# A change to a kernel

A Trainium2 kernel in raw Bass. Each change is traced through the code before it is run; then its result is given, and at the end why.

## The inputs

From the reference program:

~~~python
D_MODEL = 1024
BATCH = 1
SEQ = 256
DEPTH = 1
DEC_BATCH = 8
DEC_SEQ = 4
PAST_LEN = 2048
PAGE_SIZE = 128
D_MIX = D_MODEL
D_CONV = D_MIX // 2
D_POOL = D_MIX - D_CONV
CONV_HEADS = 8
CONV_W = 3
POOL_WINDOWS = (2, 4, 8, 16)
N_POOL_GROUPS = len(POOL_WINDOWS)
POOL_GROUP = D_POOL // N_POOL_GROUPS
POOL_BUF = max(POOL_WINDOWS) - 1
D_IN = 3 * D_CONV + D_POOL
N_EXPERTS = 32
TOP_K = 4
D_FF = D_MODEL
SWIGLU_LIMIT = 7.0
SWIGLU_ALPHA = 1.702
EPS = 1e-5
kernel_name = "hymba_conv_pool_moe_step"
_drawn_inputs = setup_inputs
def setup_inputs(seed: int = 0) -> dict:
    key = jax.random.key(seed)
    ks = jax.random.split(key, 20)
    f = jnp.float32
    n = lambda k, s, sc: jax.random.normal(k, s, f) * sc
    return {
        "x_prompt": n(ks[0], (BATCH, SEQ, D_MODEL), 1.0),
        "x_sample": n(ks[1], (DEC_BATCH, DEC_SEQ, D_MODEL), 1.0),
        "state_conv": n(ks[2], (DEPTH, DEC_BATCH, CONV_W - 1, D_CONV), 1.0),
        "state_pool": n(ks[3], (DEPTH, DEC_BATCH, POOL_BUF, D_POOL), 1.0),
        "norm_mix_g": 1.0 + n(ks[4], (DEPTH, D_MODEL), 0.01),
        "w_in": n(ks[5], (DEPTH, D_MODEL, D_IN), D_MODEL ** -0.5),
        "conv_w": n(ks[6], (DEPTH, CONV_W, D_CONV), CONV_W ** -0.5),
        "pool_w": n(ks[7], (DEPTH, N_POOL_GROUPS, POOL_GROUP, POOL_GROUP), POOL_GROUP ** -0.5),
        "pool_scale": 1.0 + n(ks[8], (DEPTH, D_POOL), 0.1),
        "w_out": n(ks[9], (DEPTH, D_MIX, D_MODEL), D_MIX ** -0.5),
        "norm_ffn_g": 1.0 + n(ks[10], (DEPTH, D_MODEL), 0.01),
        "router_w": n(ks[11], (DEPTH, D_MODEL, N_EXPERTS), D_MODEL ** -0.5),
        "router_b": n(ks[12], (DEPTH, N_EXPERTS), 0.01),
        "exp_w1": n(ks[13], (DEPTH, N_EXPERTS, D_MODEL, 2 * D_FF), D_MODEL ** -0.5),
        "exp_b1": n(ks[14], (DEPTH, N_EXPERTS, 2 * D_FF), 0.01),
        "exp_w2": n(ks[15], (DEPTH, N_EXPERTS, D_FF, D_MODEL), D_FF ** -0.5),
        "exp_b2": n(ks[16], (DEPTH, N_EXPERTS, D_MODEL), 0.01),
        "final_norm_g": 1.0 + n(ks[17], (D_MODEL,), 0.01),
    }
def setup_inputs(seed=0):
    import zlib
    import numpy as np
    out = dict(_drawn_inputs(seed))
    spreads = {}
    factors = {'router_b': 2.938, 'exp_b1': 8.0, 'exp_b2': 8.0, 'final_norm_g': 5.725}
    for name, (base, spread) in spreads.items():
        noise = np.random.default_rng([zlib.crc32(name.encode()), seed]).standard_normal(out[name].shape)
        drawn = base * np.exp(spread * noise) if base else spread * noise
        out[name] = __import__('jax').numpy.asarray(drawn.astype(out[name].dtype))
    for name, factor in factors.items():
        out[name] = (out[name] * factor).astype(out[name].dtype)
    return out
~~~

## The kernel

This version passes the check below. Parts that the changes do not touch are left out, as marked.

~~~python
from contextlib import ExitStack
import concourse.bass as bass
from concourse import mybir
F32 = mybir.dt.float32
F32R = mybir.dt.float32r
I32 = mybir.dt.int32
U32 = mybir.dt.uint32
ALU = mybir.AluOpType
ACT = mybir.ActivationFunctionType
AX = mybir.AxisListType
P = 128
BANK = 512
# ... lines 13 to 18 left out
SLOTS = 64
UNITS = 4
# ... lines 21 to 23 left out
        self.sem, self.base, self.n = sem, 0, 0
    def inc(self, instruction, by=1):
# ... lines 26 to 29 left out
def hybrid_moe_layer(nc, x_prompt, x_sample, state_conv, state_pool, norm_mix_g, w_in, conv_w,
# ... lines 31 to 33 left out
    _, NP, D = x_prompt.shape
    NB, NT, _ = x_sample.shape
    NS = NB * NT
    T = NP + NS
    DC, DPL = state_conv.shape[3], state_pool.shape[3]
    CB, PB = state_conv.shape[2], state_pool.shape[2]
    E = router_w.shape[2]
    F = exp_w2.shape[2]
    KD = D // P
    KC = DC // P
    NTILE = (T + P - 1) // P
    rows = [min(P, T - P * t) for t in range(NTILE)]
    NG = len(WINDOWS)
    PAIRS = E // 2
    HALF = PAIRS // 2
    ROUNDS = (T + SLOTS - 1) // SLOTS
    W1N = 2 * F // BANK
    YN = D // BANK
# ... lines 52 to 55 left out
    CY = CL - CB
    ctx = ExitStack()
    with ctx:
        def sb(name, shape, dt=F32):
            return ctx.enter_context(nc.sbuf_tensor(name, shape, dt))
        def sem(name):
            return ctx.enter_context(nc.semaphore(name))
# ... lines 63 to 66 left out
        x_acc = sb("x_acc", [P, NTILE, D])
        x_norm = sb("x_norm", [P, NTILE, D])
# ... lines 69 to 73 left out
        gain = sb("gain", [P, D])
        back = sb("back", [P, 2, T], F32R)
# ... lines 76 to 85 left out
        ident = sb("ident", [P, P])
        before = sb("before", [P, P], F32R)
# ... lines 88 to 97 left out
        rms = sb("rms", [P, 3, NTILE])
# ... lines 99 to 110 left out
        psum = ctx.enter_context(nc.psum_tensor("psum", [P, 8, BANK], F32))
# ... lines 112 to 115 left out
        ring_w2 = ring[:].rearrange("p u e (j n) -> p u e j n", j=4)
# ... lines 117 to 169 left out
        x_high_samples = nc.alloc_sbuf_tensor_at("x_high_samples", [P, D], F32R, offset=work_at + 4 * D)
        x_low = nc.alloc_sbuf_tensor_at("x_low", [P, NTILE, D], F32R, offset=x_norm_at)
# ... lines 172 to 177 stand in the diff
        z_conv_parts = nc.alloc_sbuf_tensor_at("z_conv_parts", [P, KC, 2 * T], F32R, offset=work_at + 4 * KC * T)
        HIGH, LOW = slice(0, T), slice(T, 2 * T)
        OUT_BLOCKS = [(k, n) for ks in (range(KC, KD), range(KC)) for n in range(YN) for k in ks]
# ... lines 181 to 190 left out
        assert last_s + NG * NS <= 6 * D + 1024
        squared = (w2_flat[:, conv_at:conv_at + D], gain[:], w2_flat[:, conv_at:conv_at + D])
        LOW_ON_DVE = (0,)
        IN_COLUMNS = (3, 1, 2, 0)
# ... lines 195 to 206 stand in the diff
        REST_ORDER = (2, 0, 1)
        FIRST_SQUARES, LAST_SQUARES = NTILE, 3 * NTILE
# ... lines 209 to 220 left out
        states_landed = sem("states_landed")
        consts_landed = sem("consts_landed")
# ... lines 223 to 228 stand in the diff
        dve_step = sem("dve_step")
        pool_step = sem("pool_step")
        consts_made = sem("consts_made")
# ... lines 232 to 236 left out
        squares = sem("squares")
# ... lines 238 to 283 left out
        counts_ready = sem("counts_ready")
        g_final_landed = sem("g_final_landed")
# ... lines 286 to 289 left out
        used = sem("used")
# ... lines 291 to 293 left out
        y_ready = sem("y_ready")
# ... lines 295 to 311 left out
        h_t_read = sem("h_t_read")
        y_high_ready = sem("y_high_ready")
        y_low_ready = sem("y_low_ready")
        spread = sem("spread")
        spread_read = sem("spread_read")
        gained = sem("gained")
        sample_gained = sem("sample_gained")
        last_added = sem("last_added")
        final_act = sem("final_act")
        final_dve = sem("final_dve")
# ... lines 322 to 338 left out
        def arrivals(h, at_unit):
            return 64 * h + {-1: -16, 0: 16, 1: 32, 2: 64}[at_unit // UNITS]
        def reg(engine, value, top):
            return value if isinstance(value, int) else engine.snap(value, min_val=0, max_val=top)
        def more_rounds(engine):
            return engine.value_load(more_i[0:1, 0:1], min_val=0, max_val=ROUNDS - 1)
        def rounds_after_first(engine, more, run):
            with engine.If(more > 0):
                with engine.Fori(1, ROUNDS) as r:
                    with engine.If(more >= r):
                        run(r)
                    engine.nop()
                engine.nop()
            engine.nop()
        @block.sync
        def _(sp):
# ... lines 355 to 385 left out
            def load_w1(pair, i, slot, first=0, end=4, signal=None):
                kk, e = divmod(i, 2)
                rows = exp_w1[0][bass.ds(pair * 2 + e, 1), kk * 4 * P:(kk + 1) * 4 * P, :]
                nc.sync.dma_start(ring_w1[:, slot, first:end],
                                  rows.rearrange("e (p j) n -> p (e j) n", j=4)[:, first:end]
                                  ).then_inc(signal or landed[slot], 16)
            def load_w2(pair, kk, e, slot):
# ... lines 393 to 398 stand in the diff
                    nc.sync.dma_start(ring_w2[:, slot, e, first:end],
                                      rows.rearrange("e (p j) n -> p (e j) n", j=4)[:, first:end]).then_inc(signal, 16)
            def load_held():
                rows = exp_w1[0][PAIRS * 2 - 4, 0:4 * P, :]
                nc.sync.dma_start(held[:], rows.rearrange("(p j) n -> p j n", j=4)[:, 0:2]).then_inc(held_landed, 16)
            def load_first(h, pair):
                for i in range(4):
                    sp.wait_ge(used, 12 * h + i - 3)
                    load_w1(pair, i, i)
            def load_period(h, b, pair, last=False, kept=False):
# ... lines 409 to 419 stand in the diff
                        for e in range(2):
                            load_w2(pair - 1, i, e, slot)
            def load_second():
                sp.wait_ge(row_used, 1)
                load_w1(1, 0, 0, 0, 1, begun_landed[0])
                for i in range(2):
                    sp.wait_ge(half_used, i + 1)
                    load_w1(1, i, i, 0 if i else 1, 2, begun_landed[i])
                for i in range(2):
                    sp.wait_ge(used, i + 1)
                    load_w1(1, i, i, 2, 4)
                for i in range(2, 4):
                    sp.wait_ge(half_used, i + 1)
                    load_w1(1, i, i, 0, 2, begun_landed[i])
                    sp.wait_ge(used, i + 1)
                    load_w1(1, i, i, 2, 4)
                for i in range(2):
                    sp.wait_ge(half_used, 5 + i)
                    load_w2(0, i, 0, i)
                    sp.wait_ge(used, 5 + i)
                    load_w2(0, i, 1, i)
            def load_last(h):
# ... lines 442 to 453 stand in the diff
                    load_last(h0)
                    load_first(h0, 0)
                    load_held()
                if isinstance(r, int):
# ... lines 458 to 464 left out
                h7 = reg(nc.sync, r * HALF + HALF - 1, ROUNDS * HALF)
# ... lines 466 to 469 left out
            for i in range(2):
                for j in range(2):
                    sp.wait_ge(w_mix_used, KD * (2 * i + j + 1))
                    load_step(i, j)
            load_held()
            sp.wait_ge(z_conv_made, 1)
            nc.sync.dma_start(gain[:], final_norm_g[None, :].to_broadcast([P, D])).then_inc(g_final_landed, 16)
            sp.wait_ge(w_mix_used, IN_BLOCKS + KD)
            load_step(2, 1)
            sp.wait_ge(last_ready, 2)
            load_step(3, 0)
            sp.wait_ge(w_mix_used, IN_BLOCKS + 2 * KD)
            load_step(2, 0)
            sp.wait_ge(x1_turned, 2 * NTILE)
            load_step(3, 1)
            pairs(0)
            sp.wait_ge(counts_ready, 1)
# ... lines 487 to 502 stand in the diff
            sp.wait_ge(cache_stored, 16 * (3 + NB))
        @block.tensor
        def _(pe):
            mm = nc.tensor.matmul
            def keep_awake(times, moving, bank=6):
                for _ in range(times):
                    mm(psum[:, bank, 0:moving.shape[-1]], ident[:], moving, start=True, stop=True)
# ... lines 510 to 515 left out
            for t in range(NTILE):
                if t == 2:
                    pe.wait_ge(vec_begun, 16)
                    nc.tensor.transpose(psum[:, 7, 0:KD], vec_rows[0:KD], ident[0:KD, 0:KD]).then_inc(front_t, 1)
# ... lines 520 to 592 left out
            def route(m):
                g = m % 2
                pe.wait_ge(x1_ready, m + 1)
                mm(psum[g * E:(g + 1) * E, 7, 0:T], router_g[:, m, :], x1_t[:, m, :], start=(m < 2), stop=(m >= KD - 2),
                   skip_group_check=True)
# ... lines 598 to 602 left out
            for i, (k, n) in enumerate(OUT_BLOCKS):
# ... lines 604 to 609 left out
                first, final = k == KC, k == KC - 1
# ... lines 611 to 655 left out
            def add_b1(h, b, banks=range(W1N)):
                pe.wait_ge(picked_b1, 2 * h + b + 1)
                for bank in banks:
                    g, e = divmod(bank, 2)
                    mm(psum[:, bank, :], pick_b1[:, e], bias_parts[:, g, :], start=True, stop=False,
                       skip_group_check=True)
            def add_b2(h, b, y_bank=4):
                pe.wait_ge(picked_b2, 2 * h + b)
                for c in range(YN):
                    own = slice(2 * E * c, 2 * E * (c + 1))
                    mm(psum[:, y_bank + c, :], pick_b2[own], bias_parts[own, 2, :], start=True, stop=False,
                       skip_group_check=True)
            def gather_half(c):
                own = slice(c * BANK, (c + 1) * BANK)
# ... lines 670 to 724 left out
            def turn_caches():
# ... lines 726 to 728 left out
                for i in range(KC):
                    own = slice(i * P, (i + 1) * P)
                    turn(psum[0:CB, CACHE_BANK, own], u_first[:, i, :])
                    turn(psum[32:32 + NB * CB, CACHE_BANK, own], u_last[:, i, :])
# ... lines 733 to 739 stand in the diff
                direct = first and isinstance(h, int)
                if j == 0:
                    if direct or (isinstance(h, int) and h + b == 1):
# ... lines 743 to 749 stand in the diff
                    if late and b == 0 and i == 1 and j == 0 and g == 1:
                        add_b1(h, b, (3,))
                    if late and b == 1 and i == 0 and j < 2 and g == 1 - j:
                        pe.wait_ge(h_ready, 1 + j)
                        add_b1(h, b, (2 + j,))
                    for c in range(2):
                        weights = held if kept and j < 2 else ring_w1[:, slot]
                        last = mm(psum[c * SLOTS:(c + 1) * SLOTS, bank, :], gathered_t[:, 4 * kk + j, e, :],
                                  weights[:, j, (2 * g + c) * BANK:(2 * g + c + 1) * BANK],
                                  start=False, stop=(kk == 1 and j == 3), skip_group_check=True)
                if j == 3:
                    last.then_inc(used, 1)
                elif direct and i + j == 0:
# ... lines 763 to 793 stand in the diff
                    pe.wait_ge(h_t_read, 4 * h + 2 * b - 1 + j)
                    if j == 0:
                        pe.wait_ge(y_low_ready, 4 * h + 2 * b - 2)
                        pe.wait_ge(back_read, 2 * h + b - 1)
                else:
                    pe.wait_ge(spread_read, 12 * h + 6 * b - 13 + j)
                z = back[:, b, t * P:t * P + rows[t]]
                mm(psum[0:rows[t], 6 + j % 2, :], z, y_high[:, c, :], start=True, stop=False)
                mm(psum[0:rows[t], 6 + j % 2, :], z, y_low[:, c, :], start=False, stop=True).then_inc(spread, 1)
            def period(h, b, first=False, spreads=True, final=False, kept=False):
                direct = first and isinstance(h, int)
                second = isinstance(h, int) and h + b == 1
# ... lines 806 to 814 left out
                for i, j in steps:
# ... lines 816 to 818 left out
                    if (i, j) == (2, 0):
                        if direct:
                            gather_right()
                        if spreads:
                            pe.wait_ge(spread_read, 12 * h + 6 * b - 6)
                        elif not first:
                            pe.wait_ge(h_t_read, 4 * h + 2 * b)
                        turn_back(h, b)
                        if direct:
                            turn_right()
                    if direct and i % 2 == 0:
# ... lines 830 to 836 stand in the diff
                    if second and (i, j) == (0, 3):
                        pe.wait_ge(gt_read, KD)
                        turn_hidden(h, b)
                    if second and (i, j) == (2, 3):
# ... lines 841 to 848 left out
                elif not final:
                    pe.wait_ge(y_low_ready, 4 * h + 2 * b - 2)
                    if second:
                        pe.wait_ge(cache_read, 1)
                    add_b2(h, b)
# ... lines 854 to 887 stand in the diff
                    pe.wait_ge(bias_step, 6)
                    pe.wait_ge(x_half_copied, NTILE)
                    add_b1(0, 0, range(3))
                    keep_awake(1, ident[:], bank=7)
                    pe.wait_ge(x_norm_ready, NTILE)
                    pe.wait_ge(place_ready, 1)
                    gather_first(0)
                    pe.wait_ge(most_read, 1)
                    gather_first(1)
                else:
                    finish(reg(nc.tensor, r * HALF - 1, ROUNDS * HALF), h0)
                    pe.wait_ge(spread_read, 12 * h0)
                    gather(h0, 0)
                    turn_gathered(h0, 0)
                period(h0, 0, first=True, spreads=False)
                period(h0, 1, spreads=False)
                with nc.tensor.Fori(1, HALF - 1) as m:
# ... lines 905 to 919 stand in the diff
            nc.scalar.dma_start(x_acc[:, 1, :], x_prompt[0][P:2 * P, :]).then_inc(x_landed[1], 16)
            nc.scalar.dma_start(vec_rows[G_MIX:G_MIX + KD, :],
                                norm_mix_g[0].rearrange("(k c) -> k c", c=P)).then_inc(vec_begun, 16)
            nc.scalar.dma_start(x_acc[0:NS, 2, :], x_sample.rearrange("b t d -> (b t) d")).then_inc(x_landed[2], 16)
# ... lines 924 to 977 left out
            for i in range(3 + NB):
# ... lines 979 to 981 left out
                if i < 9:
# ... lines 983 to 985 left out
                    else:
                        if q == 1:
                            act.wait_ge(bias_high_ready, part + 1)
                        own = slice(2 * E * (q - 1), 2 * E * (q - 1) + E)
# ... lines 990 to 1023 left out
            for i, t in enumerate(REST_ORDER):
                act.wait_ge(x1_turned, NTILE + 1 + i)
                A(permuted(high_of(t)[:, BANK:D]), natural(psum[0:rows[t], TURNED_BANKS[1][t], :]), ACT.Copy,
                  scale=rms[0:rows[t], 1, t:t + 1]).then_inc(x_norm_ready, 1)
            for t in REST_ORDER:
                act.wait_ge(x_norm_ready, t + 1)
                A(high_of(t)[:, 0:BANK], x_norm[0:rows[t], t, 0:BANK], ACT.Copy).then_inc(x_high_made, 1)
            act.wait_ge(x_high_made, 1)
            A(x_low[NS:2 * NS, 2, :], high_of(2).bitcast(F32), ACT.Copy).then_inc(x_high_made, 1)
            def copy_gathered(h, b):
                for i, c in enumerate(gather_order(h, b)):
                    act.wait_ge(g_ready, 4 * h + 2 * b + i - 1)
                    A(gathered_rows[:, c * BANK:(c + 1) * BANK], psum[:, 6 + c, :], ACT.Copy).then_inc(g_read, 1)
            def copy_gathered_t(h, b):
                for c in range(2):
# ... lines 1039 to 1048 stand in the diff
                for at_row, n in ((0, CB), (32, NB * CB), (64, PB), (96, NS)):
                    last = A(cache_rows[at_row:at_row + n], psum[at_row:at_row + n, CACHE_BANK, :], ACT.Copy)
                last.then_inc(cache_read, 1)
# ... lines 1052 to 1059 left out
            def sigmoids(h, b):
                for c in range(2):
                    act.wait_ge(gate_ready, 4 * h + 2 * b + c + 1)
                    A(sig[:, c, :], gate_act[:, c, :], ACT.Sigmoid, scale=SWIGLU_ALPHA).then_inc(sig_ready, 1)
            def high_y(h, b, at_used, y_bank=4):
                for c in range(YN):
                    if c < YN - 1:
                        act.wait_ge(y_ready, 2 * h + b)
                    else:
                        act.wait_ge(used, at_used)
                    A(y_high[:, c, :], psum[:, y_bank + c, :], ACT.Copy, scale=gate_of[:, 1 - b:2 - b]).then_inc(y_high_ready, 1)
            def period(h, b, first=False, final=False):
                if not first:
                    copy_hidden_t(h, b)
# ... lines 1074 to 1079 stand in the diff
                if not first:
                    act.wait_ge(back_read, 2 * h + b)
                    if isinstance(h, int) and h + b == 1:
# ... lines 1083 to 1089 stand in the diff
                h0 = reg(nc.scalar, r * HALF, ROUNDS * HALF)
                if isinstance(r, int):
                    copy_first(2)
                    copy_first(3)
                    act.wait_ge(right_ready, 1)
                    A(gathered_rows[:, BANK:D], psum[:, 7, :], ACT.Copy).then_inc(right_read, 1)
                    act.wait_ge(right_t_ready, 1)
                    for k in range(4):
                        gain_gathered(4 + k, psum[:, 7, k * P:(k + 1) * P]).then_inc(first_read, 1)
                else:
                    finish(h0)
                    copy_gathered(h0, 0)
                    copy_gathered_t(h0, 0)
                period(h0, 0, first=True)
                period(h0, 1)
                with nc.scalar.Fori(1, HALF - 1) as m:
                    h = reg(nc.scalar, r * HALF + m, ROUNDS * HALF)
                    period(h, 0)
                    period(h, 1)
                h7 = reg(nc.scalar, r * HALF + HALF - 1, ROUNDS * HALF)
                period(h7, 0)
                period(h7, 1, final=True)
            round_of(0)
            act.wait_ge(counts_ready, 1)
            more = more_rounds(nc.scalar)
# ... lines 1115 to 1142 stand in the diff
            step = Counter(dve_step)
            def then(ins):
                step.inc(ins)
# ... lines 1146 to 1170 left out
            def pick_w1(pair):
                for c in range(2):
                    own = slice(2 * E * c, 2 * E * (c + 1))
# ... lines 1174 to 1251 left out
            for w in range(3):
                for j in range(KC):
                    wcol = vecs[:, CONV_W + KC * w + j:CONV_W + KC * w + j + 1]
                    src = u_pad[:, j, w:w + CY]
# ... lines 1256 to 1284 left out
            for i in range(3):
                dve.wait_ge(bias_high_ready, i + 1)
                for q in (1, 3):
                    own = slice(E * q, E * (q + 1))
# ... lines 1289 to 1297 left out
            def own(table, pair):
# ... lines 1299 to 1346 left out
            def add_spread(h, b, j):
                c, t = divmod(j, NTILE)
                dve.wait_ge(spread, 12 * h + 6 * b - 11 + j)
                V.tensor_tensor(x_acc[0:rows[t], t, c * BANK:(c + 1) * BANK],
                                x_acc[0:rows[t], t, c * BANK:(c + 1) * BANK],
                                psum[0:rows[t], 6 + j % 2, :], ALU.add).then_inc(spread_read, 1)
# ... lines 1353 to 1370 left out
            def low_y(h, b, y_bank=4):
                for c in range(YN):
                    dve.wait_ge(y_high_ready, 4 * h + 2 * b - 1 + c)
                    V.scalar_tensor_tensor(out=y_low[:, c, :], in0=psum[:, y_bank + c, :], scalar=gate_of[:, 1 - b:2 - b],
                                           in1=y_high[:, c, :].bitcast(F32), op0=ALU.mult,
                                           op1=ALU.subtract).then_inc(y_low_ready, 1)
            def period(h, b, pair, first=False, spreads=True, final=False):
# ... lines 1378 to 1397 left out
                if not first:
                    V.tensor_copy(pick_b2[:], picked(pair - 1)).then_inc(picked_b2, 1)
                activate(h, b, 12 * h + (8 if b else 4 if first else 2))
                if final:
                    dve.wait_ge(used, 12 * h + 9)
# ... lines 1403 to 1420 stand in the diff
                    finish(h0)
                    pick_w1(0)
                    V.tensor_scalar(slot_id[:], slot_id[:], float(SLOTS), None, ALU.add).then_inc(slot_step, 1)
# ... lines 1424 to 1426 left out
                if isinstance(r, int):
# ... lines 1428 to 1432 left out
                    V.tensor_copy(more_i[:], more_f[:]).then_inc(counts_ready, 1)
                    V.tensor_copy(place[NS:2 * NS, 2], place[0:NS, 2].bitcast(F32))
                    V.tensor_copy(rank[NS:2 * NS, 2, 0:E], rank[0:NS, 2, 0:E])
                    for i, t in enumerate(REST_ORDER):
                        dve.wait_ge(x_norm_ready, NTILE + 1 + i)
                        V.scalar_tensor_tensor(
# ... lines 1439 to 1441 left out
                            op0=ALU.mult, op1=ALU.subtract).then_inc(x_low_made, 1)
# ... lines 1443 to 1450 left out
                h7 = reg(nc.vector, r * HALF + HALF - 1, ROUNDS * HALF)
                period(h7, 0, PAIRS - 2)
                period(h7, 1, PAIRS - 1, final=True)
            round_of(0)
# ... lines 1455 to 1472 stand in the diff
            G = nc.gpsimd
            G.memset(ident[:], 0.0)
            G.memset(ones[:].bitcast(F32), 1.0).then_inc(pool_step, 1)
# ... lines 1476 to 1488 left out
            def first_rms():
                pool.wait_ge(squares, FIRST_SQUARES)
                step.inc(G.tensor_scalar(rms[:, 0, :], sumsq[:, 0, :], 1.0 / D, EPS, ALU.mult, ALU.add))
                pool.wait_ge(pool_step, step.now())
                G.tensor_tensor(rms[:, 0, :], rms[:, 0, :], half[:], ALU.pow).then_inc(rms_ready, 1)
# ... lines 1494 to 1501 left out
            for c, (k, n) in enumerate(OUT_BLOCKS, IN_BLOCKS):
                cols = slice(n * BANK, (n + 1) * BANK)
                pool.wait_ge(w_high_ready, c + 1)
                G.tensor_tensor(w_out_low[:, k, cols], w_out_sb[:, k, cols], high_buffer(c).bitcast(F32),
                                ALU.subtract).then_inc(w_low_ready, 1)
# ... lines 1507 to 1516 stand in the diff
          "pool_scale", "w_out", "norm_ffn_g", "router_w", "router_b", "exp_w1", "exp_b1", "exp_w2",
          "exp_b2", "final_norm_g"]
def kernel(**inputs):
# ... lines 1520 to 1528 left out
    xp, xs, sc, sp = (inputs[n].shape for n in ("x_prompt", "x_sample", "state_conv", "state_pool"))
# ... lines 1530 to 1535 left out
~~~

## The check

Each version is built for the chip and then run in the instruction-level simulator with its race detector on. The run must end, and the outputs must be finite and agree with the reference within bounds. A version can fail by a data race, a semaphore race, a deadlock, NaN or inf, wrong values, a read of memory that it has not written, or a refusal by the build. The simulator fills memory that was never written with NaN and refuses most reads of bytes that still belong to an earlier tile.

## Change 1, to the kernel above

~~~diff
--- before.py
+++ after.py
@@ -172,6 +172,7 @@
         gathered_t = work[:, 4, :].rearrange("p (k e n) -> p k e n", k=KD, e=2)
         gathered_rows = work[:, 7, :]
         h_t = work[:, 5, :].rearrange("p (k e n) -> p k e n", k=KD, e=2)
+        h_t_last = gathered_t
         y_high = nc.alloc_sbuf_tensor_at("y_high", [P, YN, BANK], F32R, offset=work_at + 4 * 6 * D)
         y_low = nc.alloc_sbuf_tensor_at("y_low", [P, YN, BANK], F32R, offset=work_at + 4 * 7 * D)
         z_conv = flat_h[:, 0:KC * T].rearrange("p (k n) -> p k n", k=KC)
@@ -195,12 +196,12 @@
         IN_BANKS = (4, 0, 4, 0)
         def mix_bank(m):
             return (m + KC) % KD
-        FINAL_DVE = ((0, 0), (2, 1), (0, 1))
-        FINAL_ACT = ((1, 0), (1, 1), (2, 0))
-        LAST_BANKS = (6, 7, 2, 3, 4, 5)
-        LAST_ADDS = (0, 1, 3, 4, 5)
-        LAST_ORDER = (0, 2, 1, 3, 4, 5)
-        GAINED = ((1, 0), (1, 1))
+        LAST_BANKS = (2, 3, 4, 6, 7, 5)
+        LAST_SEEDS = (0, 1, 3, 4)
+        LAST_ORDER = (0, 1, 2, 5, 3, 4)
+        FINAL_DVE = (3, 4, 5)
+        FINAL_ACT = (0, 1, 2)
+        GAINED_DVE = (0, 1)
         FIRST_BANKS = (7, 3, 6, 4)
         CACHE_BANK = 5
         TURNED_BANKS = ((0, 1, 2), (4, 5, 6))
@@ -223,6 +224,7 @@
         landed = [sem(f"landed{u}") for u in range(UNITS)]
         half_landed = [sem(f"half_landed{u}") for u in range(UNITS)]
         third_landed = sem("third_landed")
+        w1_half_landed = sem("w1_half_landed")
         held_landed = sem("held_landed")
         bias_landed = sem("bias_landed")
         stored = sem("stored")
@@ -393,6 +395,12 @@
                 rows = exp_w2[0][bass.ds(pair * 2 + e, 1), kk * 4 * P:(kk + 1) * 4 * P, :]
                 nc.sync.dma_start(ring[:, slot, e, :],
                                   rows.rearrange("e (p j) n -> p (e j n)", j=4)).then_inc(landed[slot], 16)
+            def load_w2_columns(pair, kk, slot, c, first, end, signal):
+                own = slice(c * BANK, (c + 1) * BANK)
+                for e in range(2):
+                    rows = exp_w2[0][bass.ds(pair * 2 + e, 1), kk * 4 * P:(kk + 1) * 4 * P, own]
+                    nc.sync.dma_start(ring_w2[:, slot, e, first:end, own],
+                                      rows.rearrange("e (p j) n -> p (e j) n", j=4)[:, first:end]).then_inc(signal, 16)
             def load_w2_rows(pair, kk, slot, first, end, signal):
                 for e in range(2):
                     rows = exp_w2[0][bass.ds(pair * 2 + e, 1), kk * 4 * P:(kk + 1) * 4 * P, :]
@@ -409,11 +417,16 @@
                 first = 4 if b else -2
                 for i in range(4):
                     sp.wait_ge(used, 12 * h + first + i - 3)
-                    load_w1(pair, i, (first + i) % UNITS, first=2 if kept and i == 0 else 0)
+                    slot = (first + i) % UNITS
+                    if last and i == 3:
+                        load_w1(pair, i, slot, 0, 2, w1_half_landed)
+                        load_w1(pair, i, slot, 2, 4)
+                    else:
+                        load_w1(pair, i, slot, first=2 if kept and i == 0 else 0)
                 for i in range(2):
                     sp.wait_ge(used, 12 * h + first + 4 + i - 3)
                     slot = (first + 4 + i) % UNITS
-                    if last and i == 1:
+                    if last:
                         load_w2_rows(pair - 1, i, slot, 0, 2, half_landed[slot])
                         load_w2_rows(pair - 1, i, slot, 2, 4, landed[slot])
                     else:
@@ -442,12 +455,13 @@
                 for i in range(2):
                     slot = (i - 2) % UNITS
                     sp.wait_ge(used, 12 * h - 2 + i - 3)
-                    load_w2_rows(PAIRS - 1, i, slot, 0, 2, half_landed[slot])
                     if i == 0:
+                        load_w2_rows(PAIRS - 1, i, slot, 0, 2, half_landed[slot])
                         load_w2_rows(PAIRS - 1, i, slot, 2, 4, landed[slot])
                     else:
-                        load_w2_rows(PAIRS - 1, i, slot, 2, 3, third_landed)
-                        load_w2_rows(PAIRS - 1, i, slot, 3, 4, landed[slot])
+                        load_w2_columns(PAIRS - 1, i, slot, 0, 0, 4, half_landed[slot])
+                        load_w2_columns(PAIRS - 1, i, slot, 1, 0, 2, third_landed)
+                        load_w2_columns(PAIRS - 1, i, slot, 1, 2, 4, landed[slot])
             def pairs(r):
                 h0 = reg(nc.sync, r * HALF, ROUNDS * HALF)
                 if not isinstance(r, int):
@@ -487,16 +501,17 @@
             more = more_rounds(nc.sync)
             rounds_after_first(nc.sync, more, pairs)
             load_last(reg(nc.sync, more * HALF + HALF, ROUNDS * HALF))
-            def store_half(t, n):
-                own = slice(n * BANK, (n + 1) * BANK)
+            def store_half(j):
+                c, t = divmod(j, NTILE)
+                own = slice(c * BANK, (c + 1) * BANK)
                 nc.sync.dma_start(y_prompt[0][t * P:(t + 1) * P, own], x_norm[:, t, own]).then_inc(stored, 16)
+            sp.wait_ge(final_act, 1)
+            store_half(FINAL_ACT[0])
             sp.wait_ge(final_dve, 1)
-            store_half(0, 0)
-            sp.wait_ge(final_act, 1)
-            store_half(1, 0)
-            sp.wait_ge(final_act, 2)
-            store_half(1, 1)
+            store_half(FINAL_DVE[0])
             sp.wait_ge(final_dve, 2)
+            store_half(FINAL_DVE[1])
+            sp.wait_ge(final_dve, 3)
             sp.wait_ge(final_act, 3)
             nc.sync.dma_start(y_sample.rearrange("b t d -> (b t) d"), x_norm[0:NS, 2, :]).then_inc(stored, 16)
             sp.wait_ge(stored, 16 * 6)
@@ -733,7 +748,7 @@
                     turn(psum[64:64 + PB, CACHE_BANK, own], v_first[:, i, :])
                     last = turn(psum[96:96 + NS, CACHE_BANK, own], v_last[:, i, :])
                 last.then_inc(cache_ready, 1)
-            def first_product(h, b, i, j, first=False, late=False, kept=False):
+            def first_product(h, b, i, j, first=False, late=False, kept=False, halves=False):
                 kk, e = divmod(i, 2)
                 at_unit = i if first else (4 if b else -2) + i
                 slot = at_unit % UNITS
@@ -743,7 +758,9 @@
                         pe.wait_ge(begun_landed[slot], 16 * (b + 1 if i else 2 * b + 1))
                     if kept:
                         pe.wait_ge(held_landed, 2 * h + 2)
-                if j == (2 if direct or kept else 0):
+                    if halves:
+                        pe.wait_ge(w1_half_landed, 2 * h + 2)
+                if j == (2 if direct or kept or halves else 0):
                     pe.wait_ge(landed[slot], arrivals(h, at_unit))
                 for g in range(2):
                     bank = 2 * g + e
@@ -763,31 +780,49 @@
                     last.then_inc(row_used, 1)
                 elif j == 1 and isinstance(h, int) and (direct or (h + b == 1 and i < 2)):
                     last.then_inc(half_used, 1)
-            def second_product(h, b, at_unit, i, h8=None, thirds=False, y_bank=4, between=None):
+            def second_product(h, b, at_unit, i):
                 slot = at_unit % UNITS
-                whole = 64 * h if at_unit < 0 else arrivals(h, at_unit)
-                pe.wait_ge(h_t_read, 4 * h + 2 * b )
-                if h8 is None:
-                    pe.wait_ge(landed[slot], whole)
+                pe.wait_ge(h_t_read, 4 * h + 2 * b)
+                pe.wait_ge(landed[slot], arrivals(h, at_unit))
                 for j in range(4):
-                    if h8 is not None and j == 0:
-                        pe.wait_ge(half_landed[slot], 4 * h8)
-                    if thirds and j == 2:
-                        pe.wait_ge(third_landed, 4 * h8)
-                    if h8 is not None and j == (3 if thirds else 2):
-                        pe.wait_ge(landed[slot], whole)
                     for c in range(YN):
                         for e in range(2):
-                            last = mm(psum[e * SLOTS:(e + 1) * SLOTS, y_bank + c, :], h_t[:, 4 * i + j, e, :],
+                            last = mm(psum[e * SLOTS:(e + 1) * SLOTS, 4 + c, :], h_t[:, 4 * i + j, e, :],
                                       ring_w2[:, slot, e, j, c * BANK:(c + 1) * BANK],
                                       start=False, stop=(i == 1 and j == 3), skip_group_check=True)
                         if i == 1 and j == 3 and c < YN - 1:
                             last.then_inc(y_ready, 1)
                     if j == 3:
                         last.then_inc(used, 1)
-                    if between is not None and j >= 1:
-                        between(2 * j - 2)
-                        between(2 * j - 1)
+            def half_product(h8, hidden, slot, i, a, y_bank):
+                if a == 0:
+                    pe.wait_ge(half_landed[slot], 4 * h8)
+                else:
+                    pe.wait_ge(landed[slot], 64 * h8)
+                for j in (2 * a, 2 * a + 1):
+                    for c in range(YN):
+                        for e in range(2):
+                            last = mm(psum[e * SLOTS:(e + 1) * SLOTS, y_bank + c, :], hidden[:, 4 * i + j, e, :],
+                                      ring_w2[:, slot, e, j, c * BANK:(c + 1) * BANK],
+                                      start=False, stop=(i == 1 and j == 3), skip_group_check=True)
+                        if i == 1 and j == 3 and c < YN - 1:
+                            last.then_inc(y_ready, 1)
+                if a == 1:
+                    last.then_inc(used, 1)
+            def last_unit(h8):
+                for c in range(YN):
+                    for j in range(4):
+                        if c == 0 and j == 0:
+                            pe.wait_ge(half_landed[3], 4 * h8)
+                        if c == 1 and j == 0:
+                            pe.wait_ge(third_landed, 4 * h8)
+                        if c == 1 and j == 2:
+                            pe.wait_ge(landed[3], 64 * h8)
+                        for e in range(2):
+                            last = mm(psum[e * SLOTS:(e + 1) * SLOTS, c, :], h_t_last[:, 4 + j, e, :],
+                                      ring_w2[:, 3, e, j, c * BANK:(c + 1) * BANK],
+                                      start=False, stop=(j == 3), skip_group_check=True)
+                    last.then_inc(y_ready if c == 0 else used, 1)
             def spread_tile(h, b, j):
                 c, t = divmod(j, NTILE)
                 if j < 2:
@@ -830,7 +865,8 @@
                         pe.wait_ge(first_read, 2 * i + j + 1)
                     if second and i % 2 == 0:
                         pe.wait_ge(gt_read, 2 * i + j + 1)
-                    first_product(h, b, i, j, first, late=direct or second, kept=kept and i == 0)
+                    first_product(h, b, i, j, first, late=direct or second, kept=kept and i == 0,
+                                  halves=final and i == 3)
                     if spreads and (i, j) in ((0, 1), (0, 3), (1, 1)):
                         spread_tile(h, b, 4 * i + j - 1)
                         spread_tile(h, b, 4 * i + j)
@@ -854,34 +890,58 @@
                     second_product(h, b, 8 if b else 2, 0)
                     turn_gathered(h + b, 1 - b)
                     second_product(h, b, 9 if b else 3, 1)
-            def last_tile(h8, j, bank, start):
+            def seed(j):
                 c, t = divmod(j, NTILE)
-                z = back[:, 1, t * P:t * P + rows[t]]
+                mm(psum[0:rows[t], LAST_BANKS[j], :], ident[0:rows[t], 0:rows[t]],
+                   x_acc[0:rows[t], t, c * BANK:(c + 1) * BANK], start=True, stop=False)
+            def last_tile(b, j, bank, start, stop):
+                c, t = divmod(j, NTILE)
+                z = back[:, b, t * P:t * P + rows[t]]
                 mm(psum[0:rows[t], bank, :], z, y_high[:, c, :], start=start, stop=False)
-                mm(psum[0:rows[t], bank, :], z, y_low[:, c, :], start=False, stop=True).then_inc(spread, 1)
+                return mm(psum[0:rows[t], bank, :], z, y_low[:, c, :], start=False, stop=stop)
             def finish(h7, h8, end=False):
                 pe.wait_ge(y_low_ready, 4 * h7)
                 add_b2(h7, 1)
-                second_product(h7, 1, 8, 0)
-                second_product(h7, 1, 9, 1, h8)
+                pe.wait_ge(h_t_read, 4 * h7 + 2)
+                half_product(h8, h_t, 0, 0, 0, 4)
+                half_product(h8, h_t, 0, 0, 1, 4)
                 pe.wait_ge(back_read, 2 * h8)
                 turn_hidden(h8, 0)
+                half_product(h8, h_t, 1, 1, 0, 4)
+                if end:
+                    seed(0)
+                    seed(1)
+                half_product(h8, h_t, 1, 1, 1, 4)
                 add_b2(h8, 0, y_bank=0)
-                second_product(h8, 0, -2, 0, h8, y_bank=0, between=lambda j: spread_tile(h8, 0, j))
-                second_product(h8, 0, -1, 1, h8, thirds=True, y_bank=0)
-                pe.wait_ge(spread_read, 12 * h8 - 6)
+                pe.wait_ge(h_t_read, 4 * h8)
                 if end:
-                    keep_awake(1, ident[:])
-                    mm(psum[0:NS, LAST_BANKS[2], :], ident[0:NS, 0:NS], x_acc[0:NS, 2, 0:BANK], start=True, stop=False)
-                for j in range(YN * NTILE):
-                    if j % NTILE == 0:
-                        pe.wait_ge(y_low_ready, 4 * h8 + j // NTILE - 1)
-                    if end:
-                        last_tile(h8, j, LAST_BANKS[j], start=(j != 2))
-                    else:
+                    seed(3)
+                    seed(4)
+                half_product(h8, h_t_last, 2, 0, 0, 0)
+                if end:
+                    pe.wait_ge(y_low_ready, 4 * h8 - 2)
+                    for j in LAST_SEEDS:
+                        last_tile(0, j, LAST_BANKS[j], start=False, stop=False)
+                    for j in (2, 5):
+                        last_tile(0, j, LAST_BANKS[j], start=True, stop=False)
+                else:
+                    for j in range(YN * NTILE):
+                        spread_tile(h8, 0, j)
+                half_product(h8, h_t_last, 2, 0, 1, 0)
+                last_unit(h8)
+                if end:
+                    for n, j in enumerate(LAST_ORDER):
+                        if n % NTILE == 0:
+                            pe.wait_ge(y_low_ready, 4 * h8 - 1 + n // NTILE)
+                        last_tile(1, j, LAST_BANKS[j], start=False, stop=True).then_inc(spread, 1)
+                else:
+                    pe.wait_ge(spread_read, 12 * h8 - 6)
+                    for j in range(YN * NTILE):
+                        if j % NTILE == 0:
+                            pe.wait_ge(y_low_ready, 4 * h8 - 1 + j // NTILE)
                         if j >= 2:
                             pe.wait_ge(spread_read, 12 * h8 - 7 + j)
-                        last_tile(h8, j, 6 + j % 2, start=True)
+                        last_tile(1, j, 6 + j % 2, start=True, stop=True).then_inc(spread, 1)
             def round_of(r):
                 h0 = reg(nc.tensor, r * HALF, ROUNDS * HALF)
                 if isinstance(r, int):
@@ -905,15 +965,25 @@
                     h = reg(nc.tensor, r * HALF + m, ROUNDS * HALF)
                     period(h, 0)
                     period(h, 1)
+                more = None
+                if isinstance(r, int):
+                    pe.wait_ge(counts_ready, 1)
+                    more = more_rounds(nc.tensor)
                 h7 = reg(nc.tensor, r * HALF + HALF - 1, ROUNDS * HALF)
                 period(h7, 0, kept=True)
                 period(h7, 1, final=True)
-            round_of(0)
-            pe.wait_ge(counts_ready, 1)
-            more = more_rounds(nc.tensor)
-            rounds_after_first(nc.tensor, more, round_of)
-            finish(reg(nc.tensor, more * HALF + HALF - 1, ROUNDS * HALF),
-                   reg(nc.tensor, more * HALF + HALF, ROUNDS * HALF), end=True)
+                return more
+            more = round_of(0)
+            with nc.tensor.If(more < 1):
+                finish(HALF - 1, HALF, end=True)
+            with nc.tensor.Else():
+                with nc.tensor.Fori(1, ROUNDS) as r:
+                    with nc.tensor.If(more >= r):
+                        round_of(r)
+                    nc.tensor.nop()
+                finish(reg(nc.tensor, more * HALF + HALF - 1, ROUNDS * HALF),
+                       reg(nc.tensor, more * HALF + HALF, ROUNDS * HALF), end=True)
+            nc.tensor.nop()
         @block.scalar
         def _(act):
             A = nc.scalar.activation
@@ -1039,10 +1109,10 @@
                     act.wait_ge(gt_ready, 4 * h + 2 * b + c - 1)
                     for k in range(4):
                         gain_gathered(4 * c + k, psum[:, 6 + c, k * P:(k + 1) * P]).then_inc(gt_read, 1)
-            def copy_hidden_t(h, b):
+            def copy_hidden_t(h, b, hidden=h_t):
                 for c in range(2):
                     act.wait_ge(h_t_ready, 4 * h + 2 * b + c - 1)
-                    A(h_t[:, :, c, :].rearrange("p (a j) n -> p a j n", a=2),
+                    A(hidden[:, :, c, :].rearrange("p (a j) n -> p a j n", a=2),
                       psum[:, 6 + c, :].rearrange("p (j a n) -> p a j n", j=4, a=2), ACT.Copy).then_inc(h_t_read, 1)
             def copy_caches():
                 act.wait_ge(cache_ready, 1)
@@ -1074,6 +1144,8 @@
                 if isinstance(h, int) and h + b == 1:
                     copy_caches()
                 sigmoids(h, b)
+                if final:
+                    copy_hidden_t(h, b + 1, h_t_last)
                 if not final:
                     copy_gathered(h + b, 1 - b)
                     copy_gathered_t(h + b, 1 - b)
@@ -1083,7 +1155,6 @@
                         act.wait_ge(cache_stored, 16 * (3 + NB))
                     high_y(h, b, 12 * h + (10 if b else 4))
             def finish(h8):
-                copy_hidden_t(h8, 0)
                 act.wait_ge(back_read, 2 * h8)
                 high_y(h8, 0, 12 * h8, y_bank=0)
             def round_of(r):
@@ -1115,28 +1186,30 @@
             rounds_after_first(nc.scalar, more, round_of)
             h8 = reg(nc.scalar, more * HALF + HALF, ROUNDS * HALF)
             finish(h8)
-            for j in LAST_ORDER:
+            for n, j in enumerate(LAST_ORDER):
                 c, t = divmod(j, NTILE)
                 own = (slice(0, rows[t]), t, slice(c * BANK, (c + 1) * BANK))
-                if j in LAST_ADDS:
-                    act.wait_ge(last_added, LAST_ADDS.index(j) + 1)
+                if t == 2:
+                    act.wait_ge(last_added, c + 1)
                     src = x_acc[own]
                 else:
-                    act.wait_ge(spread, 12 * h8 - 5 + j)
-                    src = psum[0:NS, LAST_BANKS[j], :]
+                    act.wait_ge(spread, 12 * h8 - 11 + n)
+                    src = psum[:, LAST_BANKS[j], :]
                 total = sumsq_right[0:rows[t], t:t + 1] if c else sumsq[0:rows[t], 2, t:t + 1]
                 A(work[0:rows[t], t, c * BANK:(c + 1) * BANK], src, ACT.Square, scale=D ** -0.5,
                   accum_out=total).then_inc(squares, 1)
             act.wait_ge(rms_ready, 4)
-            for i, (t, n) in enumerate(FINAL_ACT):
-                if (t, n) in GAINED:
+            for i, j in enumerate(FINAL_ACT):
+                c, t = divmod(j, NTILE)
+                if j in GAINED_DVE:
                     act.wait_ge(gained, i + 1)
                 else:
                     act.wait_ge(sample_gained, 1)
-                own = (slice(0, rows[t]), t, slice(n * BANK, (n + 1) * BANK))
+                own = (slice(0, rows[t]), t, slice(c * BANK, (c + 1) * BANK))
                 A(x_norm[own], x_norm[own], ACT.Copy, scale=rms[0:rows[t], 2, t:t + 1]).then_inc(final_act, 1)
-            act.wait_ge(final_dve, len(FINAL_DVE))
-            nc.scalar.dma_start(y_prompt[0][0:P, BANK:2 * BANK], x_norm[:, 0, BANK:2 * BANK]).then_inc(stored, 16)
+                if i == 1:
+                    act.wait_ge(final_act, 2)
+                    nc.scalar.dma_start(y_prompt[0][t * P:(t + 1) * P, own[2]], x_norm[own]).then_inc(stored, 16)
         @block.vector
         def _(dve):
             V = nc.vector
@@ -1403,18 +1476,26 @@
                     V.tensor_copy(pick_b2[:], picked(PAIRS - 1)).then_inc(picked_b2, 1)
                 if not first:
                     low_y(h, b)
-            def finish(h8, end=False):
+            def finish(h8):
                 for j in range(YN * NTILE):
                     add_spread(h8, 0, j)
                 low_y(h8, 0, y_bank=0)
-                for j in LAST_ADDS if end else range(YN * NTILE):
-                    if not end:
-                        add_spread(h8, 1, j)
-                        continue
-                    c, t = divmod(j, NTILE)
-                    dve.wait_ge(spread, 12 * h8 - 5 + j)
-                    own = x_acc[0:rows[t], t, c * BANK:(c + 1) * BANK]
-                    V.tensor_tensor(own, own, psum[0:rows[t], LAST_BANKS[j], :], ALU.add).then_inc(last_added, 1)
+                for j in range(YN * NTILE):
+                    add_spread(h8, 1, j)
+            def last_place(j):
+                c, t = divmod(j, NTILE)
+                return slice(0, rows[t]), t, slice(c * BANK, (c + 1) * BANK)
+            def finish_last(h8):
+                low_y(h8, 0, y_bank=0)
+                for j in (2, 5):
+                    dve.wait_ge(spread, 12 * h8 - 11 + LAST_ORDER.index(j))
+                    own = last_place(j)
+                    V.tensor_tensor(x_acc[own], x_acc[own], psum[0:NS, LAST_BANKS[j], :], ALU.add).then_inc(last_added, 1)
+                dve.wait_ge(g_final_landed, 16)
+                for j in GAINED_DVE:
+                    dve.wait_ge(squares, FIRST_SQUARES + LAST_ORDER.index(j) + 1)
+                    own = last_place(j)
+                    V.tensor_tensor(x_norm[own], psum[:, LAST_BANKS[j], :], gain[own[0], own[2]], ALU.mult).then_inc(gained, 1)
             def round_of(r):
                 h0 = reg(nc.vector, r * HALF, ROUNDS * HALF)
                 if not isinstance(r, int):
@@ -1455,18 +1536,15 @@
             dve.wait_ge(counts_ready, 1)
             more = more_rounds(nc.vector)
             rounds_after_first(nc.vector, more, round_of)
-            finish(reg(nc.vector, more * HALF + HALF, ROUNDS * HALF), end=True)
-            dve.wait_ge(g_final_landed, 16)
-            dve.wait_ge(squares, FIRST_SQUARES + LAST_ORDER.index(2) + 1)
-            V.tensor_tensor(x_norm[0:NS, 2, 0:BANK], psum[0:NS, LAST_BANKS[2], :], gain[0:NS, 0:BANK],
-                            ALU.mult).then_inc(sample_gained, 1)
+            finish_last(reg(nc.vector, more * HALF + HALF, ROUNDS * HALF))
             dve.wait_ge(squares, LAST_SQUARES)
             V.scalar_tensor_tensor(out=rms[:, 2, :], in0=sumsq[:, 2, :], scalar=EPS, in1=sumsq_right[:],
                                    op0=ALU.add, op1=ALU.add).then_inc(rms_ready, 1)
             dve.wait_ge(rms_ready, 4)
-            for t, n in FINAL_DVE:
-                own = (slice(0, rows[t]), t, slice(n * BANK, (n + 1) * BANK))
-                V.scalar_tensor_tensor(out=x_norm[own], in0=x_acc[own], scalar=rms[0:rows[t], 2, t:t + 1],
+            for j in FINAL_DVE:
+                own = last_place(j)
+                src = x_acc[own] if own[1] == 2 else psum[:, LAST_BANKS[j], :]
+                V.scalar_tensor_tensor(out=x_norm[own], in0=src, scalar=rms[own[0], 2, own[1]:own[1] + 1],
                                        in1=gain[own[0], own[2]], op0=ALU.mult, op1=ALU.mult).then_inc(final_dve, 1)
         @block.gpsimd
         def _(pool):
@@ -1507,10 +1585,9 @@
             pool.wait_ge(mean_ready, 1)
             G.tensor_tensor(rms[:, 1, :], rms[:, 1, :], half[:], ALU.pow).then_inc(rms_ready, 1)
             pool.wait_ge(g_final_landed, 16)
-            for t, n in GAINED:
-                pool.wait_ge(last_added, LAST_ADDS.index(NTILE * n + t) + 1)
-                own = (slice(0, rows[t]), t, slice(n * BANK, (n + 1) * BANK))
-                G.tensor_tensor(x_norm[own], x_acc[own], gain[own[0], own[2]], ALU.mult).then_inc(gained, 1)
+            pool.wait_ge(last_added, 1)
+            G.tensor_tensor(x_norm[0:NS, 2, 0:BANK], x_acc[0:NS, 2, 0:BANK], gain[0:NS, 0:BANK],
+                            ALU.mult).then_inc(sample_gained, 1)
             pool.wait_ge(rms_ready, 3)
             G.tensor_tensor(rms[:, 2, :], rms[:, 2, :], half[:], ALU.pow).then_inc(rms_ready, 1)
 INPUTS = ["x_prompt", "x_sample", "state_conv", "state_pool", "norm_mix_g", "w_in", "conv_w", "pool_w",
~~~

### Trace

1. The hunks, in order.
- `h_t_last = gathered_t`, which is `work[:, 4]`.
- New tables: `LAST_BANKS = (2,3,4,6,7,5)`, seeds, orders, final lists.
- New semaphore `w1_half_landed`.
- SP: `load_w2_columns`; the last w1 unit is split in two; both w2 units are split when `last`; `load_last` loads slot 3 by columns; the stores are reordered.
- PE: `halves`; `half_product`, `last_unit`, `seed`; `finish` is rewritten; `more` is read earlier; If/Else surrounds the end.
- ACT: `copy_hidden_t(h, b+1, h_t_last)` moves into the final period; squares read PSUM.
- DVE: `finish_last` replaces the end path.
- Pool: a single gain multiply.

Numbers: T=288, NTILE=3, HALF=8, ROUNDS=5. With more=0, h7=7 and h8=8. Each h from 1 to 6 adds 12 to `used`, 4 to `h_t_read` and 4 to `y_low_ready`.

2. DMA counts.
- `w1_half_landed` gains 16 per round. The wait `2*h+2` is 16 at h=7 and 32 at h=15, so it matches.
- `half_landed[0]` (first=4, slot 8%4=0) now gains 2×16=32 per round; the wait `4*h8` is 32. Slots 1 and 2 also gain 32.
- Slot 3 column 0 gives 32 to `half_landed[3]`. `third_landed` gains 32, and `landed[3]` gains 32, as before.
- `landed[0]` still gains 32 for its w2 unit. The wait `64*h8`=512 equals the old `arrivals(7,8)`=448+64.
- The split w1 unit (slot 7%4=3) gives `landed[3]` one 16, from rows 2:4, awaited at j=2.

Every wait meets the full total of its DMAs.

3. `used` in `finish`. `period(7,1)` ends at 92. The `a == 1` half products give 93, 94 and 95, and `last_unit` at c=1 gives 96. ACT `high_y(7,1)` needs 12·7+10=94 and `high_y(8,0)` needs 96. `y_ready` rises once in `half_product` (i=1, j=3, c=0) and once in `last_unit` (c=0), giving 15 and 16; these meet `2*h+b`.

4. Does the moved copy deadlock? `copy_hidden_t(7, 2, …)` waits for `h_t_ready` ≥ 28+4+c−1 = 31, 32, the same values as the old `copy_hidden_t(8,0)`. It now precedes `high_y(7,1)` on ACT. On PE, `turn_hidden(h8, 0)` follows only `y_low_ready` ≥ 28, `h_t_read` ≥ 30, the loads and `back_read` ≥ 16.
- The body of `turn_hidden` is left out.
- The lines that raise `back_read` are also left out. If the value 16 came from ACT after this copy there would be a cycle. ACT itself waits on `back_read`, which points to another engine as the source.
- PE needs `h_ready` from DVE `activate(7,1)`, which stands before `low_y` in the DVE period and needs the sigmoids, which ACT issues before the copy.

The printed lines give no cycle.

5. Overwrite of `work[:, 4]`. The copy waits on `h_t_ready`, raised by PE transposes issued after all `first_product` matmuls that read `gathered_t`. The Trainium skill, "PSUM — Partial Sum Buffer", states that matmuls start and complete in program order. The readers `half_product(h8, h_t_last, …)` stand behind `pe.wait_ge(h_t_read, 4 * h8)` = 32.

In later rounds ACT `copy_gathered_t` rewrites these bytes after `gt_ready`, which PE raises after `last_unit`. That orders the reuse.

6. Seeds 0 and 1 write banks 2 and 3. These banks held the first products of pair (7,1), which `activate` reads. `add_b2(h8, 0, y_bank=0)` overwrote banks 0 and 1 after `turn_hidden(h8,0)` without a wait of its own, so the ordering comes from inside `turn_hidden`, left out here. The transposes need the finished hidden values, made from all four banks. The seeds come after that call.

The seeds read `x_acc`. The last DVE writes are `add_spread(7,1,j)`, reaching `spread_read` = 12·7+6−6 = 84. PE waited for exactly that value at `(i, j) == (2, 0)` of `period(7,1)`. `finish_last` no longer adds to tiles 0 and 1, so the read is ordered. `ident` and `x_acc` are both F32, the pairing that the old seed used for 32 rows.

7. Seeds 3 and 4 write banks 6 and 7, which ACT reads in the moved copy. The seeds follow `pe.wait_ge(h_t_read, 4 * h8)`, reached after both copies. Closed by that line.

8. Banks 4 and 5 (j=2 uses bank 4, j=5 uses bank 5) are started with `start=True` after `y_low_ready` ≥ 30. `low_y(7,1)` waits for `y_high_ready` 29 and 30 and raises `y_low_ready` to 29 and 30, so both ACT and DVE have finished reading these banks. The same wait covers `y_high` and `y_low` as matmul inputs.

Each tile has a bank to itself, so no `start` clears another open group.

9. Overwrite of `y_high` and `y_low` by pair 15. `high_y(8,0)` waits for `y_ready` ≥ 16, raised in `last_unit` after the six `last_tile(0, …)`. `low_y(8,0)` follows `y_high_ready` 31 and 32. `gate_of` and `back` are guarded as before.

Does ACT reading bank 0 collide with PE? PE is then writing bank 1, a different bank.

10. `spread` at the end. It stands at 84, since the b=0 tiles no longer increment it. The six final tiles give 85 to 90. ACT waits for `12*h8 - 11 + n` = 85+n, and DVE waits for 87 (j=2) and 88 (j=5), which match their positions n=2 and n=3.

In `LAST_ORDER`, n=0..2 are j=0,1,2 (c=0, wait 31) and n=3..5 are j=5,3,4 (c=1, wait 32). These are the correct halves.

In a non-final `finish`, `spread` goes 85..90 and then 91..96, matching the DVE `add_spread(8,0)` and `add_spread(8,1)` waits.

11. PSUM readers on two engines. ACT squares banks 2, 3, 6 and 7. DVE reads banks 2 and 3 after `squares` ≥ 3+1 and 3+2, and banks 6 and 7 after `squares` ≥ 9. Banks 4 and 5 are read only by DVE, while PE writes other banks. Each DVE instruction has one PSUM tensor input.

The squares write `work[:, 0:3]` as before. The first of them now runs at `spread` ≥ 85, after `last_unit`, while PE still reads `y_high` and `y_low` at rows 6 and 7 of `work`, which are disjoint.

12. Final writes and stores. ACT scales j=0 and j=1 (`gained` 1, 2) and j=2 (`sample_gained`, from Pool after `last_added` ≥ 1). DVE writes j=3, 4 and 5.
- SP stores j=0, 3 and 4, and then the sample after `final_dve` 3 and `final_act` 3.
- ACT stores j=1 (t=1, c=0) after its own wait on `final_act` ≥ 2.
- That makes five stores, as in the old version; the remaining increment toward `16 * 6` is in lines left out.

The DVE writes to `x_norm` overlay `x_low`, whose PE gathers ended long before `spread` reached 85. The same-engine read, `x_acc` at j=5, is ordered through `last_added`, `squares` and `rms_ready`.

13. Early `more`. PE waits on `counts_ready` before `period(7,0)`. DVE raises it at the start of round 0, before its periods. In the If branch `finish` receives the ints 7 and 8. The printed `isinstance(h, int)` tests also require `first` or `h + b == 1`, so they stay false. The bodies of `turn_hidden` and `gather_order` are left out. `nc.tensor.Else()` is the only new construct, and the Trainium skill does not say how it builds.

14. Weighing. No printed line gives a race, a wrong count or a cycle. The riskiest new access is seeds 3 and 4 into banks 6 and 7, closed by `pe.wait_ge(h_t_read, 4 * h8)`. Next comes the `x_acc` seed read, closed by the `spread_read` wait at 84. The open risks are the `Else` form and the unprinted waits in `turn_hidden`, now called earlier. The forecast is a pass.

Verdict before the run: it passes the check (chance of passing: 66 in 100).

### Result

The version passed the check. It also gave the right result on a Trainium2 chip.

## Why change 1 passed

A near version failed with a data race:

~~~text
PsumBankConflict: PSUM bank conflict (core 0): DVE READ(psum) and the earlier Activation READ(psum) both use PSUM bank 2, partitions 0-31, and nothing orders them: the earlier instruction is Activation instruction #371 and engine DVE is only synchronized with Activation instructions through #370.
Prior Instruction I-4705 : ACT Activation wait:S[spread]>=R[Activation_tmp_4702] out=[dt.float32@work_set:[[8192, 128], [1, 512]], dt.float32@sumsq_set+6:[[9, 128], [1, 1]]] in=[dt.float32@psum_set+1024:[[4096, 128], [1, 512]], 0, 0.03125, 0] func=ActivationFunctionType.Square  update:S[squares]++1
[cut]
~~~

From that version to this one:

~~~diff
--- before.py
+++ after.py
@@ -1494,5 +1494,5 @@
                 dve.wait_ge(g_final_landed, 16)
                 for j in GAINED_DVE:
-                    dve.wait_ge(spread, 12 * h8 - 11 + LAST_ORDER.index(j))
+                    dve.wait_ge(squares, FIRST_SQUARES + LAST_ORDER.index(j) + 1)
                     own = last_place(j)
                     V.tensor_tensor(x_norm[own], psum[:, LAST_BANKS[j], :], gain[own[0], own[2]], ALU.mult).then_inc(gained, 1)
~~~

The change leaves the four prompt half-tiles in PSUM, so banks 2, 3, 6 and 7 now have two readers, ScalarE and VectorE. The rule comes from the Trainium skill, "PSUM — Partial Sum Buffer": two engines on one bank × quadrant collide, even when both only read.

An exposed place is j=0 in bank 2 (`LAST_BANKS[0]`). ACT squares it after `spread` ≥ `12 * h8 - 11 + n`, which is 85 for h8=8. In the near version the DVE gain multiply waited on the same expression, 85 and 86, which orders it behind PE only. The message names that pair: I-4705, the Square reading `psum_set+1024` (2 × 512, bank 2), against a DVE read synchronized only through Activation instruction #370, while the Square is #371.

This version waits on `squares` ≥ `FIRST_SQUARES + LAST_ORDER.index(j) + 1`: 4 for bank 2 and 5 for bank 3, raised by those Squares on completion. Banks 6 and 7 are read by DVE after `LAST_SQUARES` = 9. In the kernel before the change, among the final tiles only bank 2 had both readers, and `dve.wait_ge(squares, FIRST_SQUARES + LAST_ORDER.index(2) + 1)` ordered them. The near version on a chip: not run.

The trace in hindsight. Step 11 decided it, with the `squares` waits 4, 5 and 9.

Step 11 is also right about `work`: `y_high` and `y_low` lie at `work_at + 4 * 6 * D` and `work_at + 4 * 7 * D`, the bytes of rows 6 and 7. The message gives `work` 8192 elements per partition, and `work[:, 0:3]` ends at 3072.

Step 6 is false in "without a wait of its own": `add_b2` opens with `pe.wait_ge(picked_b2, 2 * h + b)`, 16 for h8=8, which DVE raises in the final period after `activate`. Seeds 0 and 1 stand before that call, so they do rest on `turn_hidden`. Step 4 omits the same wait, at 15 in `add_b2(h7, 1)`, from its list of what `turn_hidden(h8, 0)` follows "only"; DVE raises that value before `activate(7,1)`, so it adds no cycle.

Steps 4, 6, 12 and 13 rested on left-out lines: `turn_hidden`, the source of `back_read`, the sixth store. The pass settles these, and `nc.tensor.Else()` builds. Rounds after the first likely did not execute.

To carry over. When a change leaves a result in PSUM for both ScalarE and VectorE to read, check for each bank × quadrant that something orders the second reader behind the first, such as a wait on the first reader's semaphore; a shared wait on the matmul's semaphore orders neither against the other.
